# A change to a kernel

A Trainium2 kernel in Tile. Each change is traced through the code before it is run; then its result is given, and at the end why.

## The inputs

From the reference program:

~~~python
D_MODEL = 1024
BATCH = 1
SEQ = 256
DEPTH = 2
GRID_W = 64
CTX_LEN = 256
N_MIXERS = 2
N_LRU_LAYERS = (DEPTH + N_MIXERS - 1) // N_MIXERS
N_ATTN_LAYERS = DEPTH // N_MIXERS
D_RNN = D_MODEL
N_LRU_BLOCKS = 8
LRU_BLOCK = D_RNN // N_LRU_BLOCKS
CONV_W = 4
LRU_C = 8.0
HEAD_DIM = 64
N_HEADS = D_MODEL // HEAD_DIM
N_KV_HEADS = 4
KV_GROUP = N_HEADS // N_KV_HEADS
ROPE_THETA = 10000.0
Q_BLOCK = 128
N_EXPERTS = 16
N_EXPERT_GROUPS = 4
EXPERTS_PER_GROUP = N_EXPERTS // N_EXPERT_GROUPS
TOP_K = 2
EXPERT_FF = 512
N_MOD = 6
EPS = 1e-6
kernel_name = "hybrid_rglru_gqa_grouped_moe_dit"
~~~

The reference program's inputs, by name, type and shape:

~~~text
x: float32 [1, 256, 1024]
c: float32 [1, 1024]
ctx: float32 [1, 256, 1024]
c_ctx: float32 [1024]
ada_w: float32 [2, 1024, 6144]
ada_b: float32 [2, 6144]
norm_mix_w: float32 [2, 1024]
norm_ffn_w: float32 [2, 1024]
lru_in_w: float32 [1, 1024, 2048]
lru_conv_w: float32 [1, 4, 1024]
lru_conv_b: float32 [1, 1024]
lru_gate_a_w: float32 [1, 2, 8, 128, 128]
lru_gate_a_b: float32 [1, 2, 1024]
lru_gate_x_w: float32 [1, 2, 8, 128, 128]
lru_gate_x_b: float32 [1, 2, 1024]
lru_lambda: float32 [1, 2, 1024]
lru_out_w: float32 [1, 1024, 1024]
attn_qkv_w: float32 [1, 1024, 1536]
attn_q_norm_w: float32 [1, 64]
attn_k_norm_w: float32 [1, 64]
attn_o_w: float32 [1, 1024, 1024]
router_w: float32 [1024, 16]
router_b: float32 [16]
moe_w1: float32 [2, 16, 1024, 512]
moe_w3: float32 [2, 16, 1024, 512]
moe_w2: float32 [2, 16, 512, 1024]
~~~

## The kernel

This version passes the check below. Parts that the changes do not touch are left out, as marked.

~~~python
import itertools
from contextlib import ExitStack
import concourse.bass as bass
import concourse.tile as tile
from concourse import mybir
from concourse._compat import with_exitstack
F32 = mybir.dt.float32
F32R = mybir.dt.float32r
BF16 = mybir.dt.bfloat16
I32 = mybir.dt.int32
AF = mybir.ActivationFunctionType
ALU = mybir.AluOpType
AX = mybir.AxisListType
ET = mybir.EngineType
D = 1024
NK = 8
E = 16
FF = 512
# ... lines 19 to 25 left out
NV = 5
# ... lines 27 to 30 left out
FIRST = 4
# ... lines 32 to 47 left out
def hybrid_kernel(ctx: ExitStack, tc: tile.TileContext, x, c, ctxt, c_ctx, ada_w, ada_b, norm_mix_w, norm_ffn_w,
# ... lines 49 to 53 left out
    cp = ctx.enter_context(tc.tile_pool(reuse_waits="tile", name="const", bufs=1))
    wp = ctx.enter_context(tc.tile_pool(reuse_waits="tile", name="weights", bufs=NW))
    banks = {}
    def open_banks(name):
        banks["ctx"] = ExitStack()
        banks["pool"] = banks["ctx"].enter_context(tc.tile_pool(reuse_waits="tile", name=name, bufs=8, space=PSUM))
    open_banks("psum0")
    dp = ctx.enter_context(tc.tile_pool(reuse_waits="tile", name="dram", bufs=1, space=bass.MemoryType.DRAM))
# ... lines 62 to 66 left out
        if dbg is not None and name in dbg:
            nc.gpsimd.dma_start(dbg[name], ap)
    jobs = []
    live = {}
    state = {"sent": 0, "held": 0}
    counts, wanted, issued = {}, {}, []
# ... lines 73 to 76 left out
    def send(pool=wp):
# ... lines 78 to 83 left out
        if key[0] in ("w1", "w2", "w3") and key[2] >= FIRST:
            i, k = key[1:]
            if (i, k) not in wanted:
                cnk, eok = counts[i]
                wanted[i, k] = (nc.values_load(cnk[0:1, k:k + 1], engines=[ET.SP], min_val=0, max_val=512),
                                nc.values_load(eok[0:1, k:k + 1], engines=[ET.SP], min_val=0, max_val=E - 1))
# ... lines 90 to 109 left out
        live[key] = t, pool
# ... lines 111 to 116 left out
    def mm3(pb, wh, wl, xh, xl, start, stop):
        nc.tensor.matmul(pb, wh, xh, start=start, stop=False, skip_group_check=True)
        nc.tensor.matmul(pb, wh, xl, start=False, stop=False, skip_group_check=True)
        nc.tensor.matmul(pb, wl, xh, start=False, stop=stop, skip_group_check=True)
# ... lines 121 to 137 left out
    def moe_jobs(i):
        for e in range(E):
            for name, w, d in (("w1", moe_w1, 0), ("w3", moe_w3, 0), ("w2", moe_w2, 1)):
                for k in [e - d] + ([e] if d and e == E - 1 else []):
                    if 0 <= k < FIRST:
                        add_job((name, i, k), [(0, 4096, w[i, k].rearrange("(k p) f -> p k f", p=128))])
                    elif k >= FIRST:
# ... lines 145 to 159 left out
    ip = init.enter_context(tc.tile_pool(reuse_waits="tile", name="init", bufs=1, side="right"))
# ... lines 161 to 217 left out
        for dst, at in ((lt_b, C_LT), (io_b, C_IO), (dup_b, C_DUP)):
# ... lines 219 to 221 left out
    adx = ctx.enter_context(tc.tile_pool(reuse_waits="tile", name="adx", bufs=2))
# ... lines 223 to 303 left out
    def biases(i, conds):
        B, nj = vec(i, SH_F), len(conds)
        pr = bank()
        for z, j in enumerate(conds):
            for k in range(NK):
                nc.tensor.matmul(pr[:, z * E:(z + 1) * E], B[:, k, j:j + 1].to_broadcast([128, 128]), rw[:, k, :],
                                 start=k == 0, stop=k == NK - 1)
        nc.vector.tensor_add(rbb[:, 0:nj, :], pr[:, 0:nj * E].rearrange("p (j e) -> p j e", j=nj),
                             rb.unsqueeze(1).to_broadcast([128, nj, E]))
    class Router:
        def __init__(self, i, chunks, pool):
            self.i, self.chunks, self.pool = i, chunks, pool
            C = len(chunks)
# ... lines 317 to 399 left out
        def logits(self, n):
# ... lines 401 to 404 left out
            nc.vector.scalar_tensor_tensor(self.lg[:, n, :], pl[:, 0:E], self.ss[n], rbb[:, self.conds.index(j), :], ALU.mult, ALU.add)
    def project_out(R, src, key, fill=()):
        C = len(R.chunks)
# ... lines 408 to 452 left out
    with tc.tile_pool(reuse_waits="tile", name="big0", bufs=1) as bp:
        hctx = ExitStack()
        hctx.enter_context(tc.manual_schedule(engines={ET.Pool}))
        hp = hctx.enter_context(tc.tile_pool(reuse_waits="tile", name="h0", bufs=1))
# ... lines 457 to 478 left out
        with tc.tile_pool(reuse_waits="tile", name="n0", bufs=2) as n0, \
                tc.manual_schedule(engines={ET.PE, ET.Activation, ET.DVE}):
# ... lines 481 to 495 left out
        with tc.tile_pool(reuse_waits="tile", name="m0", bufs=1) as mp:
# ... lines 497 to 527 left out
                        r[m, d] = t
                return r
            def back(b, uc, r, pg):
                e = {}
                for d in range(2):
                    col = d * 8 + b
                    e[d] = mp.tile([128, 512], F32, tag=f"e{d}", name=f"e{d}")
                    nc.scalar.activation(e[d], r[0, d], AF.Exp, scale=k8n[:, col:col + 1])
                    nc.scalar.activation(r[0, d], r[0, d], AF.Tanh, scale=k4[:, col:col + 1])
                gl = mp.tile([128, 512], F32, tag="gl", name="gl")
                nc.scalar.activation(gl, pg, AF.Gelu_apprx_tanh)
                for d in range(2):
                    nc.scalar.activation(r[0, d], r[0, d], AF.Sqrt)
                hs = {}
                for d in range(2):
                    nc.vector.tensor_mul(r[1, d], r[1, d], uc)
                    nc.vector.scalar_tensor_tensor(r[0, d], e[d], 1.0, r[0, d], ALU.add, ALU.mult)
                    nc.vector.tensor_mul(r[1, d], r[1, d], r[0, d])
                    h = r[0, d]
                    if d == 0:
                        nc.vector.tensor_tensor_scan(h, e[d], r[1, d], 0.0, ALU.mult, ALU.add)
                    else:
                        nc.vector.tensor_tensor_scan(h[:, 255::-1], e[d][:, 255::-1], r[1, d][:, 255::-1], 0.0,
                                                     ALU.mult, ALU.add)
                        nc.vector.tensor_tensor_scan(h[:, 511:255:-1], e[d][:, 511:255:-1], r[1, d][:, 511:255:-1],
                                                     h[:, 0:1], ALU.mult, ALU.add)
                    hs[d] = h
                nc.vector.tensor_add(hs[0], hs[0], hs[1])
                nc.vector.tensor_mul(yT[:, b, :], hs[0], gl)
            u = front(0)
            pg = product("ing", 0)
            split("in", 1)
            tables(mp)
            for b in range(8):
                r = gate_mm(b, *u[1:])
                if b < 7:
                    split("ing", b + 1)
                    split_gates(b + 1)
                nxt = front(b + 1) if b < 7 else None
                ras = [ada_mm(*t) for t in EARLY[b]]
                back(b, u[0], r, pg)
                if b < 7:
                    pg = product("ing", b + 1)
                for t, ra in zip(EARLY[b], ras):
                    ada_sum(*t, ra)
                if b < 6:
                    split("in", b + 2)
                if b == 5:
                    zero = mp.tile([128, 256], F32, name="zero")
                    nc.gpsimd.memset(zero, 0.0)
                    for a in range(4):
                        nc.gpsimd.dma_start(yr0[a * 128:(a + 1) * 128, :].rearrange("p (b f) -> p b f", b=4),
                                            zero.unsqueeze(1).to_broadcast([128, 4, 256]))
                u = nxt
            for _ in range(2):
                send()
        show("yT0", yT)
        hctx.close()
        with tc.tile_pool(reuse_waits="tile", name="o0", bufs=2) as op:
            R0 = Router(0, [0, 1, 2, 3], op)
            with tc.manual_schedule(engines={ET.PE}):
                R0.spreads()
                adas(*FILL[0])
                project_out(R0, yT, "out", FILL[1])
    show("xr0", xr)
    def moe(R, after=None):
        with ExitStack() as ctx2:
            ctx2.enter_context(tc.manual_schedule(engines={ET.PE}))
            moe_(R, ctx2.enter_context(tc.tile_pool(reuse_waits="tile", name=f"route{R.i}", bufs=1, side="right")),
                 after is not None)
        if after is not None:
            for k in (("w1", E - 2), ("w3", E - 2), ("w2", E - 2), ("w1", E - 1)):
                done((k[0], R.i, k[1]), False)
            after(R.yr)
    def moe_(R, rp, early):
        i, chunks, conds, hr, yr, lg = R.i, R.chunks, R.conds, R.hr, R.yr, R.lg
        C = len(chunks)
        T = 128 * C
        NX = 2
        xg = [rp.tile([128, D], F32, name=f"xg{a}") if i == 0 else xr[:, a, :] for a in range(NX)]
# ... lines 608 to 614 stand in the diff
            cg = cst[:, C_CG:C_CG + C * E].rearrange("p (c e) -> p c e", c=C)
            def small(shape, name, dt=F32):
                return q.tile(shape, dt, name=name, bufs=1)
            G4 = C * 4
            mx = small([128, C], "mx")
            nc.vector.tensor_reduce(mx, lg, AX.X, ALU.max)
            p = small([128, C, E], "p")
            nc.vector.tensor_sub(p, lg, mx.unsqueeze(2).to_broadcast([128, C, E]))
            nc.scalar.activation(p, p, AF.Exp)
            nc.vector.tensor_copy(V[:, :, :, 0], cst[:, C_P:C_P + 1].unsqueeze(2).to_broadcast([128, C, E]))
            nc.vector.tensor_copy(V[:, :, :, 1], cg)
            nc.vector.tensor_reduce(mx, p, AX.X, ALU.add)
            nc.vector.reciprocal(mx, mx)
            nc.vector.tensor_mul(p, p, mx.unsqueeze(2).to_broadcast([128, C, E]))
            show(f"p{i}", p)
            ltm = cst[:, C_LM:C_LM + 16]
            def ranks(v, n, name):
                v3 = v.rearrange("p (n i) -> p n i", i=4)
                vj = v3.unsqueeze(2).to_broadcast([128, n, 4, 4])
                vi = v3.unsqueeze(3).to_broadcast([128, n, 4, 4])
                gt = small([128, n, 4, 2, 4], name + "g")
                nc.vector.tensor_tensor(gt[:, :, :, 1, :], vj, vi, ALU.is_equal)
                nc.vector.tensor_tensor(gt[:, :, :, 0, :], vj, vi, ALU.is_gt)
                nc.vector.tensor_mul(gt[:, :, :, 1, :], gt[:, :, :, 1, :],
                                     ltm.rearrange("p (i j) -> p i j", i=4).unsqueeze(1).to_broadcast([128, n, 4, 4]))
                rk = small([128, n * 4], name + "r")
                nc.vector.tensor_reduce(rk, gt.rearrange("p n i t j -> p (n i) (t j)"), AX.X, ALU.add)
                return rk
            pf = p.rearrange("p c e -> p (c e)")
            rk = ranks(pf, G4, "k1")
            m = small([128, C * E], "m")
            nc.vector.tensor_scalar(m, rk, 1.5, None, ALU.is_lt)
            pm = rp.tile([128, C * E], F32, name="pm")
            nc.vector.tensor_mul(pm, pf, m)
            gs = small([128, G4], "gs")
            nc.vector.tensor_reduce(gs, pm.rearrange("p (n i) -> p n i", i=4), AX.X, ALU.add)
            gk = ranks(gs, C, "k2")
            nc.vector.tensor_scalar(gk, gk, 0.5, None, ALU.is_lt)
            mb = small([128, C * E], "mb", BF16)
            for t in (mb, m):
                nc.vector.tensor_mul(t.rearrange("p (n i) -> p n i", i=4), m.rearrange("p (n i) -> p n i", i=4),
                                     gk.unsqueeze(2).to_broadcast([128, G4, 4]))
            pp = bank()
            for n in range(C):
                nc.tensor.matmul(pp[:, n * E:(n + 1) * E], lt_b, mb[:, n * E:(n + 1) * E], start=True, stop=n == 0)
                for n2 in range(n):
                    nc.tensor.matmul(pp[:, n * E:(n + 1) * E], ones_b, mb[:, n2 * E:(n2 + 1) * E], start=False,
                                     stop=n2 == n - 1)
            pcn = bank()
            for n in range(C):
                nc.tensor.matmul(pcn[:, 0:E], ones_b, mb[:, n * E:(n + 1) * E], start=n == 0, stop=n == C - 1)
            cn = rp.tile([128, E], I32, name="cn")
            cnf = rp.tile([128, E], F32, name="cnf")
            ps1 = rp.tile([128, C * E], F32, name="ps1")
            nc.vector.tensor_mul(pm, pf, m)
            mx = rp.tile([128, C], F32, name="mx")
            nc.vector.tensor_reduce(mx, pm.rearrange("p (c e) -> p c e", c=C), AX.X, ALU.add)
            nc.vector.scalar_tensor_tensor(ps1, pp[:, 0:C * E], 1.0, m, ALU.add, ALU.mult)
            nc.vector.tensor_copy(cn, pcn[:, 0:E])
            nc.vector.tensor_copy(cnf, pcn[:, 0:E])
            show(f"cn{i}", cn)
            gate = rp.tile([128, C, E], F32, name="gate")
            def values(lo, hi, gv):
                for s in range(3):
                    nc.vector.tensor_copy(V[:, :, lo:hi, 2 + s], gv[:, :, lo:hi])
                    if s < 2:
                        nc.vector.tensor_sub(gv[:, :, lo:hi], gv[:, :, lo:hi], V[:, :, lo:hi, 2 + s])
            def gates():
                nc.vector.reciprocal(mx, mx)
                nc.vector.tensor_mul(gate, pm.rearrange("p (c e) -> p c e", c=C), mx.unsqueeze(2).to_broadcast([128, C, E]))
                values(0, FIRST, gate)
        ps1v = ps1.rearrange("p (c e) -> p c e", c=C)
        work = ExitStack()
        wk = work.enter_context(tc.tile_pool(reuse_waits="tile", name=f"moe{i}", bufs=2))
        banks["ctx"].close()
        mp = work.enter_context(tc.tile_pool(reuse_waits="tile", name=f"psm{i}", bufs=2, space=PSUM))
        def mbank(tag, bufs):
            return mp.tile([128, 512], F32, tag=tag, name=tag, bufs=bufs)
        class Lists:
            def __init__(self, e, b0, nb, pool, tag):
                self.e, self.b0, self.nb, self.pool, self.tag = e, b0, nb, pool, tag
            def match(self):
                self.ohs = []
                w = 128 * self.nb
                for n in range(C):
                    oh = wk.tile([128, w], BF16, tag=f"oh{self.tag}", name="oh", bufs=2 * C if self.tag == "m" else C)
                    at = (ps1v if self.e < FIRST else psp)[:, n, self.e:self.e + 1]
                    if self.b0 == 0:
                        nc.vector.tensor_scalar(oh[:, 0:w], io_b[:, 0:w], at, None, ALU.is_equal)
                    else:
                        nc.vector.tensor_scalar(oh[:, 0:w], io_b[:, 0:w], 128.0 * self.b0, at, ALU.add, ALU.is_equal)
                    self.ohs.append(oh)
            def collect(self, lo=0, hi=NV):
                if lo == 0:
                    self.pr = mbank("ls", 1) if self.tag == "m" else mbank("py", 2)
                w = self.nb * NV
                for b in range(self.nb):
                    for n in range(C):
                        nc.tensor.matmul(self.pr[:, b * NV + lo:b * NV + hi], self.ohs[n][:, b * 128:(b + 1) * 128],
                                         V[:, n, self.e, lo:hi], start=n == 0, stop=n == C - 1)
                if hi == NV:
                    self.r1 = wk.tile([128, w], BF16, tag=f"r1{self.tag}", name="r1", bufs=2)
                    nc.vector.tensor_copy(self.r1, self.pr[:, 0:w])
            def tokens(self):
                m, tag = self.nb, self.tag
                pr = self.pr[:, 0:m * NV].rearrange("p (e c) -> p e c", e=m)
                f = wk.tile([128, m], F32, tag=f"ft{tag}", name="ft", bufs=1)
                nc.vector.tensor_reduce(f, pr[:, :, 0:2], AX.X, ALU.add)
                self.gi = self.pool.tile([128, m], I32, tag=f"gi{tag}", name="gi", bufs=1 if tag == "x" else E)
                nc.vector.tensor_scalar(self.gi, f, 1.0, cst[:, C_J:C_J + 1], ALU.mult, ALU.add)
            def index(self):
                m, w, tag = self.nb, self.nb * NV, self.tag
                px = mbank("pa", 1)
                for v in range(3):
                    nc.tensor.matmul(px[:, v * w:(v + 1) * w], dup_b[:, v * 128:(v + 1) * 128], self.r1,
                                     start=True, stop=True)
                r = wk.tile([128, 4, m, NV], F32, tag=f"r{tag}", name="r", bufs=1)
                nc.vector.tensor_copy(r[:, 0].rearrange("p e c -> p (e c)"), self.r1)
                bufs = 1 if tag == "x" else E
                nc.vector.tensor_copy(r[:, 1:4].rearrange("p v e c -> p (v e c)"), px[:, 0:3 * w])
                yi = self.pool.tile([128, 4, m], I32, tag=f"yi{tag}", name="yi", bufs=bufs)
                f = wk.tile([128, 4, m], F32, tag=f"f{tag}", name="f", bufs=1)
                nc.vector.tensor_add(f, r[:, :, :, 1], r[:, :, :, 0])
                for z, v in enumerate((0, 1, 2, 2)):
                    nc.vector.tensor_scalar(yi[:, z], f[:, z], float(1 << v), cst[:, C_J + v:C_J + v + 1], ALU.mult, ALU.add)
                gt = self.pool.tile([128, 4, m], F32, tag=f"gt{tag}", name="gt", bufs=bufs)
                nc.vector.tensor_add(gt, r[:, :, :, 4], r[:, :, :, 3])
                nc.vector.tensor_add(gt, gt, r[:, :, :, 2])
                self.yi, self.gt = yi, gt
        def gather(dst, idx, rows=128):
            nc.gpsimd.indirect_dma_start(out=dst[0:rows, :], out_offset=None, in_=hr[:, :],
                                         in_offset=bass.IndirectOffsetOnAxis(ap=idx[0:rows, :], axis=0),
                                         bounds_check=T - 1, oob_is_err=False)
        def turn(src, hT, act=True):
            for s in range(2):
                pb = mbank("tp", 2)
                for k in range(4):
                    kk = 4 * s + k
                    nc.tensor.transpose(pb[:, k * 128:(k + 1) * 128], src[:, kk * 128:(kk + 1) * 128], ident)
                dst = hT[:, 4 * s:4 * s + 4, :].rearrange("p k t -> p (k t)")
                if R.plain:
                    R.scaled(dst, pb, s, s == 1)
                elif act:
                    nc.scalar.activation(dst, pb, AF.Copy)
                else:
                    nc.vector.tensor_copy(dst, pb)
        def up(b, hT, W1, W3, s):
            p1, p3 = mbank("up", 2), mbank("up", 2)
            for pw, W in ((p1, W1), (p3, W3)):
                at = 0
                for v, t0, _ in BLOCKS[b][1]:
                    G, Tn, fg = 1 << v, 128 >> v, FF >> v
                    for k in range(NK):
                        for g in range(G):
                            nc.tensor.matmul(pw[g * Tn:(g + 1) * Tn, at:at + fg], hT[:, k, t0:t0 + Tn],
                                             W[:, k, g * fg:(g + 1) * fg], start=k == 0, stop=k == NK - 1,
                                             skip_group_check=True)
                    at += fg
            nc.scalar.activation(s[:, 0:at], p1[:, 0:at], AF.Silu)
            nc.vector.tensor_mul(s[:, 0:at], s[:, 0:at], p3[:, 0:at])
        def flip(b, s, aT, tag="pa"):
            fg = sum(FF >> v for v, _, _ in BLOCKS[b][1])
            pa = mbank(tag, 1 if tag == "pa" else 2)
            for q in range(fg // 128):
                nc.tensor.transpose(pa[:, q * 128:(q + 1) * 128], s[:, q * 128:(q + 1) * 128], ident)
            for lo in range(0, fg, 256):
                nc.vector.tensor_copy(aT[:, lo:min(fg, lo + 256)], pa[:, lo:min(fg, lo + 256)])
        def row(e, b):
            return ys[(e + b) % 2] if i else ys[3 if b else e % 3]
        def down(bk, aT, W2, ls, b, e):
            y, yo, ao = row(e, b), 0, 0
            for v, _, z in BLOCKS[bk][1]:
                G, Tn, nq, dg = 1 << v, 128 >> v, 4 >> v, D >> v
                order = sorted(range(4), key=lambda f: (f % nq, f))
                for h in range(2 if G == 1 else 1):
                    py = mbank("py", 2)
                    wd = min(dg, 512)
                    for at, f in enumerate(order):
                        g, q = divmod(f, nq)
                        for j in range(G):
                            nc.tensor.matmul(py[j * Tn:(j + 1) * Tn, 0:wd],
                                             aT[:, ao + q * 128 + g * Tn:ao + q * 128 + (g + 1) * Tn],
                                             W2[:, f, j * dg + h * 512:j * dg + h * 512 + wd],
                                             start=at == 0, stop=at == 3, skip_group_check=True)
                    dst, gate = y[:, yo + h * 512:yo + h * 512 + wd], ls.gt[:, z, b:b + 1]
                    if i == 1:
                        nc.vector.scalar_tensor_tensor(dst, py[:, 0:wd], gate, R.gfv[v][:, h * 512:h * 512 + wd],
                                                       ALU.mult, ALU.mult)
                    elif h == 0:
                        nc.vector.tensor_scalar(dst, py[:, 0:wd], gate, None, ALU.mult)
                    else:
                        nc.scalar.activation(dst, py[:, 0:wd], AF.Copy, scale=gate)
                nc.gpsimd.indirect_dma_start(out=yr[:, :].rearrange("r (g f) -> (r g) f", g=G),
                                             out_offset=bass.IndirectOffsetOnAxis(ap=ls.yi[:, z, b:b + 1], axis=0),
                                             in_=y[:, yo:yo + dg], in_offset=None, bounds_check=T * G - 1,
                                             oob_is_err=False, compute_op=ALU.add)
                yo, ao = yo + dg, ao + nq * 128
        def pick(n, base, fn, none=None):
            with tc.If(n > base + 64) as c0:
                with tc.If(n > base + 96) as c1:
                    fn(0)
                with c1.Else():
                    fn(3)
            with c0.Else():
                with tc.If(n > base + 32) as c1:
                    fn(1)
                with c1.Else():
                    with tc.If(n > base) as c2:
                        fn(2)
                    if none is not None:
                        with c2.Else():
                            none()
        main = [ET.PE, ET.Activation, ET.DVE, ET.Pool]
# ... lines 828 to 834 stand in the diff
                gather(xh, info[e].gi[:, 1:2])
        def new_hT():
            return wk.tile([128, NK, 128], F32, tag="hTe", name="hTe")
        def order():
            key = rp.tile([128, E], F32, name="key")
            nc.vector.scalar_tensor_tensor(key, cnf, 16.0, cst[:, C_KEY:C_KEY + E], ALU.mult, ALU.add)
            pk = ys[0][:, 0:E * E].rearrange("p (k e) -> p k e", k=E)
            nc.vector.tensor_tensor(pk, key.unsqueeze(1).to_broadcast([128, E, E]),
                                    key.unsqueeze(2).to_broadcast([128, E, E]), ALU.is_gt)
            nc.vector.tensor_reduce(key, pk, AX.X, ALU.add)
            nc.vector.tensor_tensor(pk, key.unsqueeze(1).to_broadcast([128, E, E]),
                                    cst[:, C_RANK + 16 * i:C_RANK + 16 * i + 16].unsqueeze(2).to_broadcast([128, E, E]),
                                    ALU.is_equal)
            t = ys[1][:, 0:C * E * E].rearrange("p (c k e) -> p c k e", c=C, k=E)
            def placed(dst, src):
                nn = src.shape[1]
                nc.vector.tensor_mul(t[:, 0:nn], pk.unsqueeze(1).to_broadcast([128, nn, E, E]),
                                     src.unsqueeze(2).to_broadcast([128, nn, E, E]))
                nc.vector.tensor_reduce(dst, t[:, 0:nn], AX.X, ALU.add)
            cnk = rp.tile([128, E], I32, name="cnk")
            eok = rp.tile([128, E], I32, name="eok")
            ck = rp.tile([128, 1, E], F32, name="ck")
            for d, src in ((cnk, cnf), (eok, cst[:, C_E:C_E + E])):
                placed(ck, src.unsqueeze(1))
                nc.vector.tensor_copy(d, ck[:, 0])
            gp = rp.tile([128, C, E], F32, name="gp")
            placed(psp, ps1v)
            placed(gp, gate)
            values(FIRST, E, gp)
            return cnk, eok
        def lists(e):
# ... lines 866 to 872 stand in the diff
            for t, ra in late["ras"]:
                ada_sum(*t, ra)
                yield
            for a in range(2):
                sx[a] = adx.tile([128, FF], F32, tag="ra", name=f"sx{a}")
                nc.gpsimd.memset(sx[a], 0.0)
            gains = R.gains()
            for _ in gains:
# ... lines 881 to 916 stand in the diff
        def weights(e, *names):
            return [take((w, i, e)).rearrange("p (k f) -> p k f", k=4 if w == "w2" else NK) for w in names]
        def rest(b, e, n, hT, W1, W3):
            with tc.If(n > 128 * b):
                W2, = weights(e, "w2")
                one = Lists(e, b, 1, wk, "x")
                one.match()
                one.collect()
                one.tokens()
                one.index()
                gather(xh, one.gi[:, 0:1])
                turn(xh, hT)
                up(0, hT, W1, W3, sr)
                aT2 = wk.tile([128, FF], F32, tag="aT2", name="aT2", bufs=1)
                flip(0, sr, aT2, "py")
                down(0, aT2, W2, one, 0, 3 * e + 2)
                if b + 1 < C:
                    rest(b + 1, e, n, hT, W1, W3)
        sr = wk.tile([128, FF], F32, name="sr", bufs=1) if C > 2 else None
        def ups(e, n, n1, hT, nxt):
            W1, W3 = weights(e, "w1", "w3")
            def ahead():
                if e + 1 < E:
                    turn(xg[(e + 1) % NX], nxt)
            def first(v):
                up(v, hT, W1, W3, sx[e % 2])
                ahead()
                if v == 0:
                    with tc.If(n > 128):
                        turn(xh, hT)
                        pick(n, 128, lambda v1: up(v1, hT, W1, W3, sx[2 + e % 2]))
                        if C > 2:
                            rest(2, e, n, hT, W1, W3)
            def none():
                with tc.If(n1 > 0):
                    ahead()
            pick(n, 0, first, none if n1 is not None else None)
        def downs(e, n):
            W2, = weights(e, "w2")
            def more(v):
                flip(v, sx[2 + e % 2], aT1, "py")
                down(v, aT1, W2, info[e], 1, e)
            def second(v):
                down(v, aT, W2, info[e], 0, e)
                if v == 0:
                    with tc.If(n > 128):
                        pick(n, 128, more)
            pick(n, 0, second)
        for e in range(E + 1):
            n1 = None
            if e < E:
                if e + 1 < E:
# ... lines 969 to 978 stand in the diff
                if e + 1 < E:
                    fetch_next(e + 1)
                if e + 3 < E:
                    fetch(e + 3)
            if e > 0:
                downs(e - 1, nb)
                if e + 1 < E:
# ... lines 986 to 992 stand in the diff
            n, nb = n1, n
        work.close()
        open_banks(f"psum{i + 1}")
    actx = ExitStack()
    late = {}
    def spare(name, dt=F32R):
        return wp.tile([128, 4096], dt, tag="w", name=name)
    def enter(yr):
        def pool(name, bufs=1):
            return actx.enter_context(tc.tile_pool(reuse_waits="tile", name=name, bufs=bufs))
        hlo = pool("h1").tile([128, NK, 512], F32R, name="hlo1")
        bp = pool("big1")
        kT = bp.tile([128, 4, 512], F32R, name="kT")
        kTl = bp.tile([128, 4, 512], F32R, name="kTl")
        vv = bp.tile([128, 4, 256], F32, name="vv")
        ap = pool("a1")
        def wide(name, dt=F32R):
            return spare(name, dt).rearrange("p (k f) -> p k f", k=NK)
        wkv, wkvl, hhi = wide("wkv"), wide("wkvl"), wide("hhi")
        misc = spare("misc", F32)
        qd = [misc[:, 2048 + 1024 * z:3072 + 1024 * z].rearrange("p (h b f) -> p h b f", h=8, b=2) for z in range(2)]
        gf = [misc[:, 2048 + 1024 * z:3072 + 1024 * z] for z in range(2)]
        n1 = ExitStack()
        yp = n1.enter_context(tc.tile_pool(reuse_waits="tile", name="n1", bufs=1))
        ys = [misc[:, 1024 * z:1024 * z + 1024] for z in range(2)] + [yp.tile([128, D], F32, name=f"y{z}") for z in (2, 3)]
        A, B = scale_vec(1, SC_M, 96, "am1"), vec(1, SH_M)
        def parts(key, hi, lo, k, low):
            w = take(key).rearrange("p (k f) -> p k f", k=NK)[:, k, :]
            nc.scalar.activation(hi[:, k, :], w, AF.Copy)
            low.tensor_sub(lo[:, k, :], w, hi[:, k, :])
        with tc.manual_schedule(engines={ET.PE, ET.Activation, ET.DVE, ET.Pool}):
            for k in range(NK):
                parts(("qkv", 2), wkv, wkvl, k, (nc.vector, nc.gpsimd)[k % 2])
            for j in (1, 0):
                spread(gf[j], vec(0, G_F), j)
        rope = ap.tile([128, 2, 2, 2, 64], F32, name="rope", bufs=1)
        for m in range(2):
            for n in range(2):
                cos = cst[:, C_COS + n * 64:C_COS + n * 64 + 64]
                sin = cst[:, C_SIN + n * 64:C_SIN + n * 64 + 64].rearrange("p (a t f) -> p a t f", a=2, t=2)
                nc.vector.tensor_mul(rope[:, m, n, 0, :], cos, qkw[:, m, :])
                wv = qkw[:, m, :].rearrange("p (a t f) -> p a t f", a=2, t=2)
                sv = rope[:, m, n, 1, :].rearrange("p (a t f) -> p a t f", a=2, t=2)
                for t in range(2):
                    nc.vector.tensor_mul(sv[:, :, t, :], sin[:, :, t, :], wv[:, :, 1 - t, :])
        order = tc.manual_schedule(engines={ET.PE})
        order.__enter__()
        biases(1, [1])
        warm = ap.tile([128, 1], F32, name="warm", bufs=1)
        nc.scalar.activation(warm, gf[0][:, 0:1], AF.Square)
        nc.scalar.activation(warm, warm, AF.Sqrt)
        ss, kvs = {}, {}
        for a in (2, 3, 0, 1):
            state["after"] = nc.sync.dma_start(ys[a], yr[a * 128:(a + 1) * 128, :])
        done(("w2", 0, E - 1))
        done(("w3", 0, E - 1), False)
        done(("qkv", 2), False)
        wq, wql = wide("wq"), wide("wql")
        def gain(a):
            (nc.gpsimd, nc.vector)[a // 2].tensor_mul(ys[a], ys[a], gf[a // 2])
        def add(a):
            nc.vector.tensor_add(xr[:, a, :], xr[:, a, :], ys[a])
            junk = ap.tile([128, D], BF16, tag="rtmp", name="junk", bufs=1)
            ss[a] = ap.tile([128, 1], F32, tag="ss", name="ss", bufs=4)
            nc.scalar.activation(junk, xr[:, a, :], AF.Square, accum_out=ss[a])
            nc.scalar.activation(ss[a], ss[a], AF.Sqrt, bias=eps, scale=1.0 / D)
        def modulated(a):
            nc.vector.reciprocal(ss[a], ss[a])
            if a < 2:
                nc.scalar.activation(ys[a], xr[:, a, :], AF.Copy, scale=ss[a])
            else:
                nc.vector.tensor_scalar(ys[a], xr[:, a, :], ss[a], None, ALU.mult)
        def turn(a):
            j, ts = a // 2, slice(a * 128, a * 128 + 128)
            pbs = [bank(), bank()]
            for h in range(2):
                for k in range(4):
                    nc.tensor.transpose(pbs[h][:, k * 128:(k + 1) * 128], ys[a][:, (4 * h + k) * 128:(4 * h + k + 1) * 128],
                                        ident)
            for h in range(2):
# ... lines 1073 to 1165 left out
        with tc.manual_schedule(engines={ET.PE, ET.Activation, ET.DVE, ET.Pool}):
# ... lines 1167 to 1210 left out
        order.__exit__(None, None, None)
# ... lines 1212 to 1229 left out
    combos = [(pr, u, n) for pr in range(8) for u in range(2) for n in range(2)]
    class Heads:
# ... lines 1232 to 1236 left out
        def score(self, pr, u, n):
            h = 2 * pr + u
# ... lines 1239 to 1241 left out
            for sl in (slice(256, 512), slice(0, 128), slice(128, 256)) if pr == 0 else (slice(0, 512),):
# ... lines 1243 to 1252 left out
            self.pes[pr, u, n] = pe
        def flip(self, pr, u, n):
            pe = self.pes.pop((pr, u, n))
# ... lines 1256 to 1258 left out
            dst = self.pT[:, 2 * (pr % 2) + u, :, n * 128:(n + 1) * 128]
            if n == 0 and (u == 0 or pr > 3):
# ... lines 1261 to 1263 left out
        def weigh(self, pr):
            kv = pr // 2
            ob = bank()
            for s in range(4):
                for u in range(2):
                    nc.tensor.matmul(ob[64 * u:64 * u + 64, 0:256], self.vv[:, s, kv * 64:kv * 64 + 64],
                                     self.pT[:, 2 * (pr % 2) + u, s, :], start=s == 0, stop=s == 3, skip_group_check=True)
            nc.scalar.activation(oT[:, pr, :], ob[:, 0:256], AF.Copy)
# ... lines 1272 to 1279 left out
    with actx:
        heads = Heads()
        for t in range(len(combos) + 7):
            heads.step(t)
            next(late["steps"], None)
            if t in ADA_AT:
                f = FILL[2][ADA_AT.index(t)]
# ... lines 1287 to 1289 left out
    wx = ctx.enter_context(tc.tile_pool(reuse_waits="tile", name="weights1", bufs=WX))
    for _ in range(WX):
        send(wx)
    late["gp"] = ctx.enter_context(tc.tile_pool(reuse_waits="tile", name="gains", bufs=1, side="right"))
    with ExitStack() as _:
        with tc.tile_pool(reuse_waits="tile", name="o1", bufs=2) as op:
            R1 = Router(1, [2, 3], op)
            with tc.manual_schedule(engines={ET.PE}):
# ... lines 1298 to 1302 left out
def _constants():
# ... lines 1304 to 1331 left out
    a[:, C_KEY:C_KEY + 16] = np.where(x < FIRST, 65536 + 16384 * (FIRST - 1 - x), E - 1 - x)
    for i in range(2):
        a[:, C_RANK + 16 * i:C_RANK + 16 * i + 16] = list(range(FIRST)) + [FIRST + r for r in ORDERS[i]]
# ... lines 1335 to 1360 left out
~~~

## The check

Each version is built for the chip and then run in the instruction-level simulator with its race detector on. The run must end, and the outputs must be finite and agree with the reference within bounds. A version can fail by a data race, a semaphore race, a deadlock, NaN or inf, wrong values, a read of memory that it has not written, or a refusal by the build. The simulator fills memory that was never written with NaN and refuses most reads of bytes that still belong to an earlier tile. Tile gives a tile its slot at its first write; tiles of one tag take their slots in the order in which the code first writes them, while other ready work may be reordered; a deadlock over slots is found when the kernel is built.

## Change 1, to the kernel above

~~~diff
--- before.py
+++ after.py
@@ -608,7 +608,7 @@
         xh = rp.tile([128, D], F32, name="xh")
         sx = [rp.tile([128, FF], F32, name=f"sx{a}") if i == 0 or a > 1 else None for a in range(4)]
         ys = [rp.tile([128, D], F32, name=f"y{a}") for a in range(4)] if i == 0 else [xr[:, 2 + a, :] for a in range(2)]
-        for t in xg + [xh] + sx[0:2] if i == 0 else [xh]:
+        for t in xg + sx[0:2] if i == 0 else []:
             nc.gpsimd.memset(t, 0.0)
         with tc.tile_pool(reuse_waits="tile", name=f"r{i}", bufs=1) as q:
             V = rp.tile([128, C, E, NV], BF16, name="V")
@@ -828,7 +828,7 @@
         info, npool = {}, {}
         psp = rp.tile([128, C, E], F32, name="psp")
         def fetch(e):
-            npool[e] = nc.values_load((cn if e < FIRST else cnk)[0:1, e:e + 1], engines=[ET.Pool], min_val=0, max_val=T)
+            npool[e] = nc.values_load((cn if e < FIRST else counts[i][0])[0:1, e:e + 1], engines=[ET.Pool], min_val=0, max_val=T)
             pick(npool[e], 0, lambda v: gather(xg[e % NX], info[e].gi[:, 0:1], BLOCKS[v][0]))
         def fetch_next(e):
             with tc.If(npool[e] > 128):
@@ -866,7 +866,7 @@
             info[e] = Lists(e, 0, 2, rp, "m")
             info[e].match()
         def load_n(e):
-            return nc.values_load((cn if e < FIRST else cnk)[0:1, e:e + 1], engines=main, min_val=0, max_val=T)
+            return nc.values_load((cn if e < FIRST else counts[i][0])[0:1, e:e + 1], engines=main, min_val=0, max_val=T)
         hT = new_hT()
         def beside():
             banks["spare"] = lambda: mbank("up", 2)
@@ -881,36 +881,36 @@
                 yield
             banks.pop("spare")
         other = beside() if i == 1 else iter(())
-        work.enter_context(tc.manual_schedule(engines={ET.DVE, ET.Activation}))
+        work.enter_context(tc.manual_schedule(engines={ET.DVE, ET.Activation, ET.Pool}))
         lists(0)
         info[0].collect(0, 2)
         info[0].tokens()
         fetch(0)
         next(other, None)
+        lists(1)
         gates()
-        info[0].collect(2, NV)
-        lists(1)
-        fetch_next(0)
-        info[1].collect()
+        info[1].collect(0, 2)
         info[1].tokens()
         fetch(1)
+        info[0].collect(2, NV)
         next(other, None)
-        info[0].index()
+        nc.gpsimd.memset(xh, 0.0)
+        fetch_next(0)
+        info[1].collect(2, NV)
         lists(2)
-        info[2].collect()
-        info[2].tokens()
         next(other, None)
-        info[1].index()
-        lists(3)
         next(other, None)
-        info[2].index()
-        info[3].collect()
         turn(xg[0], hT)
         next(other, None)
-        fetch(2)
-        work.enter_context(tc.manual_schedule(engines={ET.Pool}))
-        cnk, eok = counts[i] = order()
-        lists(4)
+        def others():
+            info[0].index()
+            info[2].collect()
+            info[2].tokens()
+            fetch(2)
+            info[1].index()
+            lists(3)
+            info[2].index()
+            info[3].collect()
         n, nb = load_n(0), None
         aT = wk.tile([128, 512], F32, name="aT", bufs=1)
         aT1 = wk.tile([128, 512], F32, name="aT1", bufs=1)
@@ -969,10 +969,14 @@
                     n1 = load_n(e + 1)
                 nxt = new_hT() if e + 1 < E else None
                 ups(e, n, n1, hT, nxt)
+                if e == 0:
+                    others()
                 hT = nxt
                 if e + 2 < E:
                     done(("w1", i, e))
                     done(("w3", i, e))
+                if e == 1:
+                    info[4].collect()
                 if e + 3 < E:
                     info[e + 3].tokens()
                     info[e + 3].index()
@@ -986,7 +990,10 @@
                     done(("w2", i, e - 1))
             if e < E:
                 flip(0, sx[e % 2], aT)
-                if e + 4 < E:
+                if e == 0:
+                    counts[i] = order()
+                    lists(4)
+                elif e + 4 < E:
                     info[e + 4].collect()
                 if e + 5 < E:
                     lists(e + 5)
~~~

### Trace

1. The diff, hunk by hunk.
- 608: `xh` leaves the early memset list. With i = 0 the list is `xg + sx[0:2]`, with i = 1 it is empty.
- 828 and 866: `cnk` becomes `counts[i][0]` in `fetch` and `load_n` for e >= FIRST.
- 881: Pool joins DVE and Activation in the manual schedule at that point. The prologue is reordered so that `info[1].collect(0, 2)`, `tokens`, `fetch(1)` come before `info[0].collect(2, NV)`. `memset(xh)` now stands before `fetch_next(0)`. `info[1].collect(2, NV)` follows. `others()` gathers index 0, collect 2, tokens 2, `fetch(2)`, index 1, lists 3, index 2, collect 3. Tags include PSUM "ls", "pa"; SBUF "ohm", "r1m", "ftm", "gim".
- 969: `others()` is called after `ups` at e = 0; `info[4].collect()` at e = 1.
- 986: `counts[i] = order()` and `lists(4)` move to the end of e = 0; `collect` for e + 4 runs from e = 1.

2. xh. Its first gather is `fetch_next`, whose printed body ends `gather(xh, info[e].gi[:, 1:2])`. Is any row of `xh` read before something writes it? `nc.gpsimd.memset(xh, 0.0)` stands directly before `fetch_next(0)`, and the first reader, `turn(xh, hT)`, is inside `ups(0)`, later. These two writers are on GpSimd and share the tile, so Tile adds the dependency. With i = 1, `xg` is `xr[:, a, :]`, already filled. This part holds.

3. The "ls" bank. `collect` allocates only when lo is 0: `self.pr = mbank("ls", 1) if self.tag == "m" else mbank("py", 2)`. `lists(e)` makes `Lists(e, 0, 2, rp, "m")`, so the branch is "ls", and `mbank` passes `bufs=1`. There is one slot. The other tags take pa 1, tp 2, up 2, py 2, so with ls 1 the sum is 8 banks, the whole of PSUM per the Trainium skill's page on PSUM.

4. First trips over that slot, in code order.
- `info[0].collect(0, 2)`: tile A, first matmul writes columns 0:2 and 5:7 over two blocks. A takes the slot.
- `info[0].tokens()`: DVE reads `pr[:, :, 0:2]` of A.
- `lists(1)`, `gates()`: DVE only.
- `info[1].collect(0, 2)`: lo is 0, so tile B with tag "ls" is made. Its first matmul needs the slot.
- `info[1].tokens()` reads B; `fetch(1)` uses its `gi`.
- `info[0].collect(2, NV)`: lo is 2, so `self.pr` of info[0] stays A. Matmuls write `self.pr[:, b * NV + 2:b * NV + 5]` of A, then `nc.vector.tensor_copy(self.r1, self.pr[:, 0:w])` reads A.

5. Is A released before B's first write? A tile's release depends on all its accessors, which include the matmuls and copy of `info[0].collect(2, NV)`. B is first written by `info[1].collect(0, 2)`, which stands before them. So B's first write waits for A's second collect.

6. Could PE run A's second collect first and dissolve the wait? `moe` enters `tc.manual_schedule(engines={ET.PE})` around the whole of `moe_`, and nothing printed leaves it. PE therefore keeps the written order: B's matmul, then A's matmuls. B's matmul waits for the release of A, the release waits for A's later matmuls, and these wait behind B's matmul on PE. The cycle closes. It does not depend on data: i = 0 and i = 1 run the same lines, with C = 4 and C = 2, and i = 0 meets it first.

7. Was the same cycle present before? There, `info[0].collect(0, 2)`, `tokens`, `fetch(0)`, `gates`, `info[0].collect(2, NV)` all came before `info[1].collect()`, so A had its last access before B's first write. The reorder interleaves two lives in one slot. The one-slot reading is resolved by the `bufs` argument: `mbank("ls", 1)` is untouched by the diff.

8. Might B share with "py" or take another tag? Only when tag is not "m"; info[1] is "m". That escape is closed.

9. Other "ls" users. In `others`, `info[2].collect()` comes after `info[1].collect(2, NV)`, then `info[3].collect()` after `info[2].tokens()`; `index()` reads `self.r1`, not `pr`. At e = 0 `info[3].tokens()` precedes `info[4].collect()` at e = 1, and that precedes `info[4].tokens()` there. At the end of e = 1, `info[5].collect()` follows. These are sequential lives, sound in themselves.

10. "ohm" has 2C slots, two lists at a time. `lists(2)` stands after `info[0].collect(2, NV)` and `info[1].collect(2, NV)`; `lists(3)` after `info[2].collect()`. `lists(4)` and `lists(5)` stand after `info[3].collect()`, and `lists(6)` at e = 1 after `info[4].collect()`. No more than two are live.

11. "r1m" has 2 slots: info[0], info[1], then info[2] after `info[0].index()`; info[3] after `info[1].index()` and `info[2].index()`. Ordered.

12. `counts[i]`. `fetch(4)` is called at e = 1 and `load_n(4)` at e = 3, both after `counts[i] = order()` at the end of e = 0. `send` also reads `counts[i]` for keys with index >= FIRST. The first such job is ("w1", i, 4), the twelfth in `moe_jobs`, and `done(("w1", i, 0))` now runs before `order`. Whether it is reached that early depends on NW, whose line is left out; nothing rests on it.

13. `order` uses `ys[0]` and `ys[1]` as scratch. At the end of e = 0 no `down` has run, since `downs` needs e > 0, so no row in `ys` is pending. `V[:, :, FIRST:E]` is written by `values(FIRST, E, gp)` before `info[4].collect()` reads it.

14. `others` and the gathers: `fetch(2)` writes `xg[0]` after `turn(xg[0], hT)`; `fetch(3)` writes `xg[1]` after `ahead()` in `ups(0)` read it. Tile tracks both.

15. Weighing. The one fault that follows from printed lines is the slot cycle on PSUM tag "ls": one buffer, A still to be written and read by `info[0].collect(2, NV)`, B's first write placed before it on a PE held in written order. It is certain on every schedule and met when the kernel is built, before any read or value could go wrong. The unseen NW question is at most a possible build error and ranks below. The forecast is a deadlock over slots.

Verdict before the run: it deadlocks (chance of passing: 4 in 100).

### Result

The version deadlocked.

~~~text
DeadlockException: Deadlock detected!
Tile w_3181 (needed by I-3182, InstDMACopy from kernel.py::101) is waiting for a slot of tag 'w' (without tag= or offset=, a tile's tag is its name) of pool 'weights' (bufs=7); all of that tag's slots are held by w_1634, w_1758, w_1772, w_1814, w_1828, w_1885, w_2058.
Tile ls_2236 (needed by I-2237, InstMatmult from kernel.py::713) is waiting for a slot of tag 'ls' (without tag= or offset=, a tile's tag is its name) of pool 'psm0' (bufs=1); all of that tag's slots are held by ls_2182.
If the tiles on a line above must be live at the same time, raise bufs= for their tag or give some of them another tag.
  line 1363, in kernel: with _tile.TileContext(nc) as tc:
~~~

## Trying a fix

Steps 5 and 6 found it: `ls_2236`, wanted by I-2237, is `info[1]`'s bank, and `ls_2182` is `info[0]`'s, awaiting a second collect behind it on PE. The `w_3181` line, with its 7 held weight slots, is likely a consequence. The last collect of `info[0]` must come first.

~~~diff
--- before.py
+++ after.py
@@ -890,8 +890,8 @@
         lists(1)
         gates()
+        info[0].collect(2, NV)
         info[1].collect(0, 2)
         info[1].tokens()
         fetch(1)
-        info[0].collect(2, NV)
         next(other, None)
         nc.gpsimd.memset(xh, 0.0)
~~~

With `info[0].collect(2, NV)` directly after `gates()`, the first list ends its matmuls and its copy to `r1` before the second list takes the one `ls` slot. The split collect, the late memset, `others()` and the late `order()` all stay, and PSUM stays at 8 banks. The risk is a second fault behind the first: a real cycle over the 7 weight slots, or the earlier fixed order of Pool. The printed order shows neither. Chance of passing: 80 in 100.

The patched version passed the check.

The run confirms that the order of the two collects was the fault and that the `w_3181` line was its consequence; the patched version was not run on a chip. The patch cures the fault and gives up only the place of `info[0].collect(2, NV)` behind `fetch(1)`. The cause's "must come first" is too strong: a bank of another tag for list 1, such as `py`, is another place to mend.

## Why change 1 failed

The deciding rule comes from how Tile frees slots: a tag with `bufs=1` gives its slot to the next tile only after its holder's last access, so that access may not stand behind the next tile's first write on an engine kept in written order.

Before the change, `info[0].collect(2, NV)` preceded `info[1].collect()`, which kept the two lives apart.

On a chip. The build stops while the instructions are being ordered, so no program exists and nothing reaches a chip.

The trace in hindsight. Steps 4 to 6 decided it, and they hold but for one detail. Step 4 is wrong in "first matmul writes columns 0:2 and 5:7": the first matmul writes 0:2, and the matmuls of the second block write 5:7. The tile takes its slot at that first matmul either way.

Step 13 is false in "no `down` has run, since `downs` needs e > 0". For C = 4, `rest` inside `ups(0)` can call `down(0, aT2, W2, one, 0, 3 * e + 2)`, and `row(2, 0)` gives `ys[2]`. Its conclusion survives, because `order` uses `ys[0]` and `ys[1]`.

Step 12 left NW open; the message gives 7 slots for `weights`. The patched version keeps the moved `order()` call and passes, so that doubt is no fault under the check.

To carry over. When a reorder moves a tile's first write or its last access, check each tag at the point where all its slots are held. The next tile's first write must not come before the last access of the tile whose slot it needs, either on one engine held in written order or through a chain of such orders and dependences.
